# A change to a kernel

A Trainium2 kernel in raw Bass. Each change is traced through the code before it is run; then its result is given, and at the end why.

## The inputs

From the reference program:

~~~python
D_MODEL = 1024
BATCH = 1
SEQ = 1024
DEPTH = 1
CHUNK = 64
HEAD_DIM = 64
N_HEADS_SB = 8
N_HEADS_FOX = 8
D_SB = N_HEADS_SB * HEAD_DIM
D_FOX = N_HEADS_FOX * HEAD_DIM
D_FF = 4 * D_MODEL
Q_BLOCK = 128
N_IN = 3 * D_SB + 3 * D_FOX + N_HEADS_FOX
N_MOD = 6
EPS = 1e-6
kernel_name = "hybrid_stickbreak_forgetting_adaln_block"
_drawn_inputs = setup_inputs
def setup_inputs(seed: int = 0) -> dict:
    key = jax.random.key(seed)
    ks = jax.random.split(key, 20)
    f32 = jnp.float32
    nrm = lambda k, shape, s: (jax.random.normal(k, shape, f32) * s)
    D = D_MODEL
    return {
        "x": nrm(ks[0], (BATCH, SEQ, D), 1.0),
        "c": nrm(ks[1], (BATCH, D), 1.0),
        "w_ada": nrm(ks[2], (DEPTH, D, N_MOD * D), 0.2 * D ** -0.5),
        "b_ada": nrm(ks[3], (DEPTH, N_MOD * D), 0.02),
        "g_mix": 1.0 + nrm(ks[4], (DEPTH, D), 0.02),
        "w_in": nrm(ks[5], (DEPTH, D, N_IN), D ** -0.5),
        "b_f": 3.0 + nrm(ks[6], (DEPTH, N_HEADS_FOX), 0.5),
        "w_gate": nrm(ks[7], (DEPTH, D, 2 * D), D ** -0.5),
        "b_gate": nrm(ks[8], (DEPTH, 2 * D), 0.02),
        "w_out_sb": nrm(ks[9], (DEPTH, D_SB, D), D_SB ** -0.5),
        "w_out_fox": nrm(ks[10], (DEPTH, D_FOX, D), D_FOX ** -0.5),
        "w_o": nrm(ks[11], (DEPTH, D, D), D ** -0.5),
        "g_mlp": 1.0 + nrm(ks[12], (DEPTH, D), 0.02),
        "w_ff1": nrm(ks[13], (DEPTH, D, D_FF), D ** -0.5),
        "b_ff1": nrm(ks[14], (DEPTH, D_FF), 0.02),
        "w_ff2": nrm(ks[15], (DEPTH, D_FF, D), D_FF ** -0.5),
        "b_ff2": nrm(ks[16], (DEPTH, D), 0.02),
        "g_final": 1.0 + nrm(ks[17], (D,), 0.02),
    }
def setup_inputs(seed=0):
    import zlib
    import numpy as np
    out = dict(_drawn_inputs(seed))
    spreads = {}
    factors = {'g_mix': 8.0,
     'b_f': 5.929,
     'b_gate': 21.994,
     'g_mlp': 8.0,
     'b_ff1': 8.0,
     'b_ff2': 200.0,
     'g_final': 24.266}
    for name, (base, spread) in spreads.items():
        noise = np.random.default_rng([zlib.crc32(name.encode()), seed]).standard_normal(out[name].shape)
        drawn = base * np.exp(spread * noise) if base else spread * noise
        out[name] = __import__('jax').numpy.asarray(drawn.astype(out[name].dtype))
    for name, factor in factors.items():
        out[name] = (out[name] * factor).astype(out[name].dtype)
    return out
~~~

## The kernel

This version passes the check below. Parts that the changes do not touch are left out, as marked.

~~~python
from contextlib import ExitStack
import concourse.bass as bass
from concourse import mybir
P = 128
D = 1024
T = 1024
KT = D // P
HALF = 512
HEADS = 8
DH = 64
D_MIX = HEADS * DH
D_FF = 4 * D
N_MOD = 6
QB = T // P
# ... lines 15 to 19 left out
FF_CHUNKS = 4
# ... lines 21 to 26 left out
COL_GMIX, COL_GMLP, COL_BGATE, COL_BFF1, COL_C, COL_GFIN, COL_BFF2, COL_BADA = 0, 8, 16, 32, 64, 72, 80, 88
# ... lines 28 to 31 left out
DONE_WO = DONE_MERGE + 4 * KT
DONE_FF = DONE_WO + 2 * KT
FREE_F, FREE_ITER = 2, 4
FREE_MERGE = FREE_F + 2 * PAIRS * FREE_ITER
# ... lines 36 to 41 stand in the diff
USE_FF = (USE_WO[0] + KT // 2, USE_WO[1] + KT // 2)
V_CHUNKS = 2
def chunks_of(u):
    first = V_CHUNKS
    for w in range(u):
        first += 1 if w % QB < 4 else 2
    return list(range(first, first + (1 if u % QB < 4 else 2)))
# ... lines 49 to 51 left out
def build_block(nc, x, c, w_ada, b_ada, g_mix, w_in, b_f, w_gate, b_gate, w_out_sb, w_out_fox,
# ... lines 53 to 56 left out
    ada_t, in_t, gate_t, wo_t, ff1_t = map(tiles_of, (w_ada, w_in, w_gate, w_o, w_ff1))
# ... lines 58 to 63 left out
    KB = 1024
    R1, R2, R3, R4, R5, R6 = (base + n * KB for n in (0, 64, 128, 160, 184, 196))
    R7 = base + 204 * KB
    def at(name, offset, shape, dtype):
        return nc.alloc_sbuf_tensor_at(name, shape, dtype, offset=offset)
    h1 = [at(f"h1_{s}", R1 + n * 32 * KB, [P, KT, T], F32R) for n, s in enumerate(("hi", "lo"))]
    o_split = [at(f"o_{s}", R1 + n * 32 * KB, [P, KT, T], F32R) for n, s in enumerate(("hi", "lo"))]
    h2 = [at(f"h2_{s}", R1 + n * 32 * KB, [P, KT, T], F32R) for n, s in enumerate(("hi", "lo"))]
    ada_first = at("ada_first", R1, [P, 2 * KT, D], F32)
    y_nat = at("y_nat", R1, [P, QB, D], F32)
    gain_row = at("gain_row", R1 + 32 * KB, [P, D], F32)
# ... lines 75 to 81 stand in the diff
    q_lo = [at(f"q_lo{h}", R2 + (8 + 4 * h) * KB, [P, T], F32R) for h in range(2)]
    k_st = [at(f"k_st{h}", R2 + (16 + 4 * h) * KB, [P, T], F32R) for h in range(2)]
    v_st = at("v_st", R2 + 24 * KB, [P, QB, 2, 2, DH], F32R)
    prob = at("prob", R2 + 32 * KB, [P, 2, T], F32)
    surv = at("surv", R2 + 40 * KB, [P, 2, T], F32)
    wT = [at(f"wT_{s}", R2 + (48 + 8 * n) * KB, [P, QB, 2 * P], F32R) for n, s in enumerate(("hi", "lo"))]
    f_abs = at("f_abs", R2 + 40 * KB, [HEADS, T], F32)
    f_log = at("f_log", R2 + 44 * KB, [HEADS, T], F32)
    f_cum = at("f_cum", R2 + 48 * KB, [HEADS, T], F32)
    f_rest = at("f_rest", R2 + 52 * KB, [HEADS, T], F32)
# ... lines 92 to 94 left out
    xT = at("xT", R3, [P, KT, T], F32)
    mixed = at("mixed", R3, [P, KT, T], F32)
    res = at("res", R3, [P, KT, T], F32)
    w_raw = [at(f"w_raw{b}", R4 + 4 * b * KB, [P, KT, P], F32) for b in range(2)]
    w_hi = [at(f"w_hi{b}", R4 + (8 + 4 * b) * KB, [P, KT, P], F32R) for b in range(2)]
    w_lo = [at(f"w_lo{b}", R4 + (16 + 4 * b) * KB, [P, KT, P], F32R) for b in range(2)]
    ada = at("ada", R5, [P, 2, D], F32)
    ada_sum = at("ada_sum", R5 + 8 * KB, [P, D], F32)
    q_f = [at(f"q_f{h}", R5 + 4 * h * KB, [6, T], BF16) for h in range(2)]
# ... lines 104 to 110 stand in the diff
    fold = at("fold", R6 + 4 * KB, [P, 2 * P], F32)
    x_again = at("x_again", R6 + 4 * KB, [P, 2, HALF], F32)
    norm_b = at("norm_b", R6, [P, 2, T], F32)
    relu = at("relu", R6, [P, 2, HALF], F32)
    relu_sq = at("relu_sq", R6 + 4 * KB, [P, 2, HALF], F32)
    y_st = at("y_st", R6, [P, 2, T], F32)
    spot = [R7]
    def small(name, shape, dtype):
        n = 1
        for s in shape[1:]:
            n *= s
        t = at(name, spot[0], shape, dtype)
        spot[0] += (n * (2 if dtype == BF16 else 4) + 31) // 32 * 32
        assert spot[0] <= nc.sbuf_usable_end
        return t
    ident = small("ident", [P, P], F32)
    ones = small("ones", [P, P], F32)
    ident_b = small("ident_b", [P, P], BF16)
    mask_b = [small(f"mask_b{m}", [P, P], BF16) for m in range(2)]
    cols = small("cols", [P, PACK1 + PACK2], F32)
    mod = small("mod", [P, N_MOD * KT], F32)
    g_sc = [small(f"g_sc{n}", [P, KT], F32) for n in range(2)]
    gt_b = small("gt_b", [P, KT], F32)
    w_f_raw = small("w_f_raw", [P, KT, HEADS], F32)
# ... lines 135 to 144 stand in the diff
    inv_sum = small("inv_sum", [P, 2], F32)
    with ExitStack() as ctx:
        ps = ctx.enter_context(nc.psum_tensor("ps", [P, 8, HALF], F32))
        scores = [ps[:, 2 * s:2 * s + 2, :].rearrange("p a b -> p (a b)") for s in range(2)]
        sem = lambda name: ctx.enter_context(nc.semaphore(name))
        consts_made = sem("consts_made")
        identity_made = sem("identity_made")
# ... lines 152 to 157 stand in the diff
        ada_used, ada_summed, mod_made, mod_derived = (sem(n) for n in ("ada_used", "ada_summed", "mod_made", "mod_derived"))
        x_turned, x_kept_act, x_kept_dve, x_saved = (sem(n) for n in ("x_turned", "x_kept_act", "x_kept_dve", "x_saved"))
        squared, sq_summed, stats_done, root_done, rstd_made = (
            sem(n) for n in ("squared", "sq_summed", "stats_done", "root_done", "rstd_made"))
        normed, h_hi, h_ready = sem("normed"), sem("h_hi"), sem("h_ready")
        w_loaded = [sem(f"w_loaded{b}") for b in range(2)]
        hi_split = [sem(f"hi_split{b}") for b in range(2)]
        w_split = [sem(f"w_split{b}") for b in range(2)]
        f_w_loaded, f_w_split = sem("f_w_loaded"), sem("f_w_split")
        dense_done, dense_free = sem("dense_done"), sem("dense_free")
        f_step_dve, f_step_act, f_stored, f_loaded, f_ones = (
            sem(n) for n in ("f_step_dve", "f_step_act", "f_stored", "f_loaded", "f_ones"))
        v_copied, k_hi_done, q_hi_done = sem("v_copied"), sem("k_hi_done"), sem("q_hi_done")
        scores_ready, scores_used = sem("scores_ready"), sem("scores_used")
        scanned, max_ready, inv_ready, probs_ready = (sem(n) for n in ("scanned", "max_ready", "inv_ready", "probs_ready"))
        tp_done, tp_hi, tp_free = sem("tp_done"), sem("tp_hi"), sem("tp_free")
        av_done, av_folded, av_free = sem("av_done"), sem("av_folded"), sem("av_free")
        gate_done, gate_copied = sem("gate_done"), sem("gate_copied")
        gate_saved = [sem(f"gate_saved{b}") for b in range(2)]
        gate_back = [sem(f"gate_back{b}") for b in range(2)]
        o_hi_done, o_ready = sem("o_hi_done"), sem("o_ready")
        gate_on, merge_mul, merge_sum, merge_hi = (sem(n) for n in ("gate_on", "merge_mul", "merge_sum", "merge_hi"))
        x_back = [sem(f"x_back{b}") for b in range(2)]
        act_free, hid_hi, relu_squared, hid_ready = (sem(n) for n in ("act_free", "hid_hi", "relu_squared", "hid_ready"))
        gain_loaded, y_turned, y_kept, out_saved = (sem(n) for n in ("gain_loaded", "y_turned", "y_kept", "out_saved"))
        y_scaled = [sem(f"y_scaled{b}") for b in range(2)]
        block = ctx.enter_context(nc.Block())
        @block.sync
        def _(sp):
            for r, v in ((COL_GMIX, g_mix), (COL_GMLP, g_mlp), (COL_BGATE, b_gate), (COL_BFF1, b_ff1),
                         (COL_C, c), (COL_GFIN, g_final.rearrange("(l d) -> l d", l=1)), (COL_BFF2, b_ff2)):
                src = rows_of(v)
                sp.dma_start(pack1[r:r + src.shape[0], :], src).then_inc(small_loaded, 16)
            sp.dma_start(pack2[:, :], rows_of(b_ada)).then_inc(small_loaded, 16)
# ... lines 192 to 203 stand in the diff
                for hf in (1, 0):
                    sp.dma_start(w_raw[b][:, 4 * hf:4 * hf + 4, :], parts[hf]).then_inc(w_loaded[b], 16)
            halves = lambda w, col: [w[:, 0:4, bass.ds(col, P)], w[:, 4:8, bass.ds(col, P)]]
            def pair_loads(G, k_col, q_col, v_col, fox):
                load_w(0, 3 * G, halves(in_t, k_col))
# ... lines 209 to 211 left out
                load_w(1, 2 * G, halves(in_t, q_col))
# ... lines 213 to 215 left out
                else:
                    sp.wait_ge(f_stored, 16)
                    sp.wait_ge(f_ones, 4)
                    sp.wait_ge(scores_ready, UNITS * G)
# ... lines 220 to 256 left out
        def _(pool):
# ... lines 258 to 272 left out
            def split(b, use):
                one = ones[:, :].unsqueeze(1).broadcast_to([P, 4, P])
                pool.wait_ge(w_loaded[b], 32 * use + 32)
                for hf in range(2):
                    raw = w_raw[b][:, 4 * hf:4 * hf + 4, :]
                    hi = w_hi[b][:, 4 * hf:4 * hf + 4, :]
                    lo = w_lo[b][:, 4 * hf:4 * hf + 4, :]
                    nc.gpsimd.tensor_tensor(hi, raw, one, ALU.mult).then_inc(hi_split[b], 1)
                    pool.wait_ge(hi_split[b], 2 * use + hf + 1)
                    nc.gpsimd.tensor_tensor(lo, raw, hi.bitcast(F32), ALU.subtract).then_inc(w_split[b], 1)
            pool.wait_ge(f_w_loaded, 16)
            pool.wait_ge(consts_made, 2)
            nc.gpsimd.tensor_tensor(w_f_hi[:, :, :], w_f_raw[:, :, :], ones[:, 0:HEADS].unsqueeze(1).broadcast_to([P, KT, HEADS]),
                                    ALU.mult).then_inc(f_w_split, 1)
# ... lines 287 to 294 stand in the diff
                split(0, 3 * G + 1)
                pool.wait_ge(dense_done, done + 4)
                split(1, 2 * G + 1)
                pool.wait_ge(dense_done, done + 6)
                split(0, 3 * G + 2)
                pool.wait_ge(gate_done, START + 4 * G + 2)
                split(1, 2 * G + 2)
                pool.wait_ge(gate_done, START + 4 * G + 4)
                split(0, 3 * G + 3)
# ... lines 304 to 311 left out
            with pool.Fori(0, FF_CHUNKS * KT) as n:
                for b in range(2):
                    pool.wait_ge(dense_done, DONE_FF - 2 + 2 * (2 * n + b))
                    split(b, USE_FF[b] + n)
        @block.tensor
        def _(pe):
            pe.sem_inc(gate_done, START)
            pe.sem_inc(av_done, START)
            def three(dst, b, k, rhs, cols_, start, stop, w=None):
                hi, lo = w or (w_hi[b], w_lo[b])
                pe.matmul(dst, hi[:, k, :], rhs[0][:, k, cols_], start=start, stop=False)
# ... lines 323 to 330 stand in the diff
                        pe.wait_ge(*ready(k))
                    for hf in range(2):
# ... lines 333 to 343 stand in the diff
            pe.transpose(ps[:, 6, PACK1:PACK1 + PACK2], pack2[:, :], ident[0:PACK2, 0:PACK2]).then_inc(pack_turned, 1)
            for t in range(QB):
                pe.wait_ge(x_loaded[t], 16)
                if t >= 2:
                    pe.wait_ge(x_kept_act, t - 1)
                    pe.wait_ge(x_kept_dve, t - 1)
                for k in range(KT):
                    mm = pe.transpose(ps[:, 2 * (t % 2) + k // 4, P * (k % 4):P * (k % 4) + P],
# ... lines 352 to 365 stand in the diff
                for hf in range(2):
                    mm = three(ps[0:HEADS, 2 + hf, :], None, k, h1, halves[hf], k == 0, k == KT - 1, (w_f_hi, w_f_lo))
                    if k == KT - 1:
                        mm.then_inc(dense_done, 1)
            def attend(G, fox):
                pe.wait_ge(scores_used, START + UNITS * G)
                dense(0, 3 * G, h1, 0)
                pe.wait_ge(dense_free, FREE_F + FREE_ITER * G)
                dense(1, 2 * G, h1, 2)
# ... lines 375 to 378 left out
                def turn(idx, blocks, src):
# ... lines 380 to 383 left out
                    for n, blk in enumerate(blocks):
                        mm = pe.transpose(ps[:, 4 + idx % 2, P * n:P * n + P], src[:, P * blk:P * blk + P], ident[:, :])
# ... lines 386 to 390 left out
                def score(u):
# ... lines 392 to 400 left out
                    for c0 in range(0, n, HALF):
# ... lines 402 to 409 left out
                        mm = pe.matmul(dst, q_lo[h][:, qs], k_st[h][:, ks], start=False, stop=True)
# ... lines 411 to 416 left out
                def values(u):
# ... lines 418 to 422 left out
                    for kb in range(i + 1):
                        q0 = P if kb == i else 0
                        for s in range(2):
                            mm = pe.matmul(ps[:, 6, q0:2 * P], v_st[:, kb, h, :, :].rearrange("p a d -> p (a d)"),
                                           wT[s][:, kb, q0:2 * P], start=(kb == 0 and s == 0), stop=(kb == i and s == 1))
                    mm.then_inc(av_done, 1)
                def gate_step(s):
# ... lines 430 to 433 left out
                    use = 2 * G + 1 if tile == 0 else 3 * G + 2
# ... lines 435 to 438 left out
                    if quarter % 2 == 0:
                        pe.wait_ge(w_split[b], START + 2 * use + quarter // 2 + 1)
                    for k in (2 * quarter, 2 * quarter + 1):
                        mm = three(ps[:, 7, :], b, k, h1, halves[hf], k == 0, k == KT - 1)
                    if k == KT - 1:
                        mm.then_inc(gate_done, 1)
                for s in range(STEPS):
                    if s < UNITS:
                        score(s)
# ... lines 448 to 454 stand in the diff
                        turn_probs(s - 2)
                    gate_step(s - GATE_LAG)
            with pe.Fori(0, PAIRS) as G:
# ... lines 458 to 464 left out
            with pe.Fori(0, KT // 2) as n:
                for b in range(2):
                    pe.wait_ge(dense_free, FREE_MERGE - 2 + 2 * (2 * n + b))
                    for k in range(KT):
# ... lines 469 to 471 left out
                        for hf in range(2):
                            mm = three(ps[:, 4 * b + 2 * (k // 4) + hf, :], b, k, o_split, halves[hf],
                                       k % 4 == 0, k % 4 == 3)
                            if k % 4 == 3:
                                mm.then_inc(dense_done, 1)
            with pe.Fori(0, KT // 2) as n:
# ... lines 478 to 486 stand in the diff
                pe.wait_ge(h_ready, KT + k + 1)
                for b in range(2):
                    if k % 4 == 0:
                        pe.wait_ge(w_split[b], START + 2 * USE_FF[b] + k // 4 + 1)
                    for hf in range(2):
                        mm = three(ps[:, 2 * b + hf, :], b, k, h2, halves[hf], k == 0, k == KT - 1)
                        if k == KT - 1:
# ... lines 494 to 507 stand in the diff
                for b in range(2):
                    ff2_tile(0, n, b)
            with pe.Fori(1, FF_CHUNKS - 1) as ch:
                with pe.Fori(0, KT // 2) as n:
                    ff1_pair(ch, n)
                with pe.Fori(0, KT // 2) as n:
                    for b in range(2):
                        ff2_tile(ch, n, b)
            LAST = FF_CHUNKS - 1
            with pe.Fori(0, KT // 2) as n:
                ff1_pair(LAST, n)
            def turn_back(tile, b):
                pe.wait_ge(dense_free, FREE_LAST + 2 * tile + 2)
                pe.wait_ge(y_kept, START + 2 * tile - 2 * b)
                for t in range(QB):
                    mm = pe.transpose(ps[:, 4 + 2 * b + t // 4, P * (t % 4):P * (t % 4) + P],
                                      y_st[:, b, P * t:P * t + P], ident[:, :])
# ... lines 525 to 543 stand in the diff
            act.sem_inc(gate_copied, START)
            for b in range(2):
                act.sem_inc(gate_saved[b], 16 * START)
            A = nc.scalar.activation
            halves = [slice(0, HALF), slice(HALF, T)]
# ... lines 549 to 553 left out
            def norm_hi(which, k, tmp, h):
                act.wait_ge(normed, KT * which + k + 1)
                A(h[0][:, k, :], tmp, ACT.Identity,
                  bias=mod[:, 3 * KT * which + k:3 * KT * which + k + 1]).then_inc(h_hi, 1)
            act.wait_ge(consts_made, 6)
            for t in range(QB):
# ... lines 560 to 571 stand in the diff
            act.wait_ge(x_kept_act, QB)
            act.wait_ge(x_kept_dve, QB)
            act.dma_start(xT_dram.rearrange("k p t -> p k t"), xT[:, :, :]).then_inc(x_saved, 16)
            act.wait_ge(dense_done, DONE_F)
            A(f_abs[:, :], ps[0:HEADS, 2:4, :].rearrange("p a b -> p (a b)"), ACT.Abs,
              bias=bf_col[:, 0:1]).then_inc(f_step_act, 1)
            act.wait_ge(f_step_act, 1)
            A(f_abs[:, :], f_abs[:, :], ACT.Exp, scale=-1.0).then_inc(f_step_act, 1)
            act.wait_ge(f_step_act, 2)
            A(f_abs[:, :], f_abs[:, :], ACT.Ln, bias=ones[0:HEADS, 0:1]).then_inc(f_step_act, 1)
            act.wait_ge(f_step_dve, 8)
            act.dma_start(fparts_dram, f_parts[:, :, :]).then_inc(f_stored, 16)
            def attend(G, fox):
                done = DONE_F + DONE_ITER * G
                for hf in range(2):
                    act.wait_ge(dense_done, done + hf + 1)
                    A(k_st[0][0:DH, halves[hf]], ps[0:DH, hf, :], ACT.Copy)
                    A(k_st[1][DH:P, halves[hf]], ps[DH:P, hf, :], ACT.Copy).then_inc(k_hi_done, 1)
# ... lines 590 to 629 left out
                def scores_out(u):
# ... lines 631 to 635 left out
                    if fox:
                        act.wait_ge(max_ready, UNITS * (G - PAIRS) + u + 1)
                        A(prob[:, u % 2, 0:n], z, ACT.Exp, bias=neg_max[:, u % 2:u % 2 + 1],
                          accum_out=row_sum[:, u % 2:u % 2 + 1]).then_inc(scores_used, 1)
# ... lines 640 to 670 left out
            def merge_pair(n, last):
                for b in range(2):
                    act.wait_ge(gate_back[b], 16 * n + 16)
                    carry()
                    for m in range(2):
                        A(gates[:, b, m, :], gates[:, b, m, :], ACT.Sigmoid,
                          bias=cols[:, bass.ds(COL_BGATE + KT * m + 2 * n + b, 1)]).then_inc(gate_on, 1)
# ... lines 678 to 688 left out
            act.wait_ge(dense_free, FREE_MERGE)
# ... lines 690 to 693 left out
            def square(n):
                if n >= 2:
                    act.wait_ge(sq_summed, n - 1)
                A(sq_b[:, n % 2, :], res[:, n // 2, halves[n % 2]], ACT.Square).then_inc(squared, 1)
            act.wait_ge(x_saved, 16)
            for k in range(KT):
                for hf in range(2):
                    act.wait_ge(dense_free, FREE_WO - 1 + 2 * k + hf if k else FREE_WO)
                    act.dma_start(x_again[:, hf, :], xT_dram[k, :, halves[hf]]).then_inc(x_back[hf], 16)
                if k:
                    for hf in range(2):
                        square(2 * (k - 1) + hf)
# ... lines 706 to 714 stand in the diff
            with act.Fori(0, FF_CHUNKS) as ch:
                with act.Fori(0, KT) as n:
                    for hf in range(2):
                        act.wait_ge(dense_done, DONE_FF + 4 * KT * ch + 2 * n + hf + 1)
                        act.wait_ge(hid_ready, START + 2 * KT * ch + 2 * n + hf)
                        carry()
                        A(relu[:, hf, :], ps[:, bass.ds(2 * (n % 2) + hf, 1), :].rearrange("p a t -> p (a t)"), ACT.Relu,
                          bias=cols[:, bass.ds(COL_BFF1 + KT * ch + n, 1)]).then_inc(act_free, 1)
                        act.wait_ge(act_free, KT + 2 * KT * ch + 2 * n + hf + 1)
                        carry()
                        A(hid[0][:, bass.ds(n, 1), halves[hf]].rearrange("p a t -> p (a t)"), relu[:, hf, :],
                          ACT.Square).then_inc(hid_hi, 1)
            act.wait_ge(dense_done, DONE_FF + 4 * KT * (FF_CHUNKS - 1) + 2 * KT)
            act.dma_start(gain_row[:, :], g_final.rearrange("(l d) -> l d", l=1).partition_broadcast(P)
                          ).then_inc(gain_loaded, 16)
            with act.Fori(0, KT // 2) as n:
                for b in range(2):
                    for hf in range(2):
# ... lines 733 to 744 stand in the diff
            dve.sem_inc(tp_free, START)
            dve.sem_inc(hid_ready, START)
# ... lines 747 to 765 stand in the diff
                                ALU.add).then_inc(mod_made, 1)
            def add_square(n):
                dve.wait_ge(squared, n + 1)
                half = ss_b[:, halves[n % 2]]
                if n < 2:
                    ins = V.tensor_copy(half, sq_b[:, n % 2, :])
                else:
# ... lines 773 to 778 stand in the diff
                                       in1=h[0][:, k, :].bitcast(F32), op0=ALU.add, op1=ALU.subtract).then_inc(h_ready, 1)
            dve.wait_ge(pack_turned, 1)
            V.tensor_copy(cols[:, :], ps[:, 6, 0:PACK1 + PACK2]).then_inc(cols_made, 1)
            for t in range(QB):
                dve.wait_ge(x_turned, 2 * t + 2)
# ... lines 784 to 797 stand in the diff
                                   op0=ALU.add, op1=ALU.mult).then_inc(mod_derived, 1)
# ... lines 799 to 813 stand in the diff
            V.tensor_scalar(f_log[:, 0:HALF], fl[:, 0:HALF], bf_col[:, 0:1], 0.0, ALU.add, ALU.min).then_inc(dense_free, 1)
            V.tensor_scalar(f_log[:, HALF:T], fl[:, HALF:T], bf_col[:, 0:1], 0.0, ALU.add, ALU.min).then_inc(dense_free, 1)
            dve.wait_ge(dense_free, FREE_F)
# ... lines 817 to 819 left out
            V.tensor_tensor_scan(f_cum[:, :], f_log[:, :], ones[0:HEADS, 0:1].to_broadcast([HEADS, T]), 0.0,
                                 ALU.add, ALU.mult).then_inc(f_step_dve, 1)
# ... lines 822 to 926 left out
            with dve.Fori(0, KT // 2) as n:
                for b in range(2):
                    for hf in range(2):
                        step = 4 * n + 2 * b + hf
                        sb, fox = (gates[:, b, m, halves[hf]] for m in range(2))
                        for m, g in enumerate((sb, fox)):
                            dve.wait_ge(gate_on, 4 * n + 2 * b + m + 1)
                            dve.wait_ge(dense_done, DONE_MERGE + 8 * n + 4 * b + 2 * m + hf + 1)
                            V.tensor_tensor(g, ps[:, 4 * b + 2 * m + hf, :], g, ALU.mult).then_inc(merge_mul, 1)
                        dve.wait_ge(merge_mul, 2 * step + 2)
                        V.tensor_tensor(sb, sb, fox, ALU.add).then_inc(merge_sum, 1)
                        dve.wait_ge(merge_hi, step + 1)
                        V.tensor_tensor(merged[1][:, bass.ds(2 * n + b, 1), halves[hf]].rearrange("p a t -> p (a t)"), sb,
                                        merged[0][:, bass.ds(2 * n + b, 1), halves[hf]].rearrange("p a t -> p (a t)").bitcast(F32),
                                        ALU.subtract).then_inc(dense_free, 1)
            for k in range(KT):
                for hf in range(2):
                    dve.wait_ge(dense_done, DONE_WO + 2 * k + hf + 1)
                    dve.wait_ge(x_back[hf], 16 * k + 16)
                    V.scalar_tensor_tensor(out=res[:, k, halves[hf]], in0=ps[:, 2 * (k % 2) + hf, :],
                                           scalar=mod[:, 2 * KT + k:2 * KT + k + 1], in1=x_again[:, hf, :],
                                           op0=ALU.mult, op1=ALU.add).then_inc(dense_free, 1)
                if k:
                    add_square(2 * k - 2)
# ... lines 951 to 965 stand in the diff
            dve.wait_ge(act_free, KT)
            def hidden(ch):
                with dve.Fori(0, KT) as n:
                    for hf in range(2):
                        step = 2 * KT * ch + 2 * n + hf
                        dve.wait_ge(act_free, KT + step + 1)
                        V.tensor_tensor(relu_sq[:, hf, :], relu[:, hf, :], relu[:, hf, :], ALU.mult).then_inc(relu_squared, 1)
                        dve.wait_ge(relu_squared, step + 1)
                        dve.wait_ge(hid_hi, step + 1)
                        V.tensor_tensor(hid[1][:, bass.ds(n, 1), halves[hf]].rearrange("p a t -> p (a t)"), relu_sq[:, hf, :],
                                        hid[0][:, bass.ds(n, 1), halves[hf]].rearrange("p a t -> p (a t)").bitcast(F32),
                                        ALU.subtract).then_inc(hid_ready, 1)
            def residual(ch, n, b, out_tile=None):
                for hf in range(2):
                    step = 2 * KT * ch + 4 * n + 2 * b + hf
                    dve.wait_ge(dense_done, DONE_FF + 4 * KT * ch + 2 * KT + 4 * n + 2 * b + hf + 1)
                    dve.wait_ge(dense_free, FREE_FF - 2 * KT + step + 1)
                    tile = res[:, bass.ds(2 * n + b, 1), halves[hf]].rearrange("p a t -> p (a t)")
                    V.scalar_tensor_tensor(out=tile if out_tile is None else out_tile[:, halves[hf]], in0=ps[:, 2 * b + hf, :],
                                           scalar=mod[:, bass.ds(5 * KT + 2 * n + b, 1)], in1=tile,
                                           op0=ALU.mult, op1=ALU.add).then_inc(dense_free, 1)
# ... lines 987 to 993 left out
            def sum_squares(tile, first=False):
                for hf in range(2):
                    n = 2 * tile + hf
                    dve.wait_ge(squared, 2 * KT + n + 1)
                    dve.wait_ge(sq_summed, 2 * KT + n - 1)
                    half = ss_b[:, halves[hf]]
                    if first:
                        V.tensor_copy(half, sq_b[:, hf, :]).then_inc(sq_summed, 1)
                    else:
                        V.tensor_tensor(half, half, sq_b[:, hf, :], ALU.add).then_inc(sq_summed, 1)
            def keep(tile, b):
                for hf in range(2):
                    dve.wait_ge(y_turned, 2 * tile + hf + 1)
                    V.tensor_tensor(y_nat[:, 4 * hf:4 * hf + 4, bass.ds(P * tile, P)],
                                    ps[:, 4 + 2 * b + hf, :].rearrange("p (t d) -> p t d", d=P),
# ... lines 1009 to 1032 stand in the diff
    import numpy as np
    import concourse.bacc as bacc
    from concourse.bass_utils import run_bass_kernel_spmd
    nc = bacc.Bacc("TRN2", target_bir_lowering=False, num_devices=1)
# ... lines 1037 to 1046 left out
~~~

## The check

Each version is built for the chip and then run in the instruction-level simulator with its race detector on. The run must end, and the outputs must be finite and agree with the reference within bounds. A version can fail by a data race, a semaphore race, a deadlock, NaN or inf, wrong values, a read of memory that it has not written, or a refusal by the build. The simulator fills memory that was never written with NaN and refuses most reads of bytes that still belong to an earlier tile.

## Change 1, to the kernel above

~~~diff
--- before.py
+++ after.py
@@ -36,6 +36,7 @@
 FREE_WO = FREE_MERGE + 2 * KT
 FREE_FF = FREE_WO + 2 * KT
 FREE_LAST = FREE_FF + 2 * KT * (FF_CHUNKS - 1)
+ADA_FIRST = KT + KT // 2
 START = 1
 USE_MERGE = (3 * 2 * PAIRS, 2 * 2 * PAIRS)
 USE_WO = (USE_MERGE[0] + KT // 2, USE_MERGE[1] + KT // 2)
@@ -75,7 +76,7 @@
     x_in = at("x_in", R2, [P, KT, T], F32)
     x_scaled = at("x_scaled", R2, [P, KT, T], F32)
     sq_a = at("sq_a", R2 + 32 * KB, [P, 2, D], F32)
-    diag = at("diag", R2 + 40 * KB, [P, QB, P], F32)
+    diag_a = at("diag_a", R2 + 40 * KB, [P, QB, P], F32)
     pack1 = at("pack1", R2 + 48 * KB, [PACK1, P], F32)
     pack2 = at("pack2", R2 + 49 * KB, [PACK2, P], F32)
     q_hi = [at(f"q_hi{h}", R2 + 4 * h * KB, [P, T], F32R) for h in range(2)]
@@ -104,7 +105,7 @@
     k_f = [at(f"k_f{h}", R5 + (4 * h + 2) * KB, [6, T], BF16) for h in range(2)]
     gates = at("gates", R5, [P, 2, 2, T], F32)
     ss_b = at("ss_b", R5, [P, T], F32)
-    rstd_b = at("rstd_b", R5 + 4 * KB, [P, T], F32)
+    diag_b = at("diag_b", R5 + 4 * KB, [P, QB, P], F32)
     sq_b = at("sq_b", R5 + 8 * KB, [P, 2, HALF], F32)
     gate_st = at("gate_st", R6, [P, 2, HALF], F32)
     vT = at("vT", R6, [P, T], F32)
@@ -135,10 +136,8 @@
     w_f_hi = small("w_f_hi", [P, KT, HEADS], F32R)
     w_f_lo = small("w_f_lo", [P, KT, HEADS], F32R)
     eps_col = small("eps_col", [P, 1], F32)
-    rms_a = small("rms_a", [P, QB], F32)
-    rstd_a = small("rstd_a", [P, QB], F32)
-    rms_c = small("rms_c", [P, QB], F32)
-    rstd_c = small("rstd_c", [P, QB], F32)
+    rms = [small(f"rms{n}", [P, QB], F32) for n in range(3)]
+    rstd = [small(f"rstd{n}", [P, QB], F32) for n in range(3)]
     bf_col = small("bf_col", [HEADS, 1], F32)
     neg_max = small("neg_max", [P, 2], F32)
     row_sum = small("row_sum", [P, 2], F32)
@@ -152,6 +151,7 @@
         small_loaded = sem("small_loaded")
         x_loaded = [sem(f"x_loaded{t}") for t in range(QB)]
         x_squared, diag_made, rstd_spread = sem("x_squared"), sem("diag_made"), sem("rstd_spread")
+        ada_times_c, ada_part = sem("ada_times_c"), sem("ada_part")
         ada_in = [sem(f"ada_in{j}") for j in range(KT)]
         pack_turned, cols_made = sem("pack_turned"), sem("cols_made")
         ada_loaded = [sem(f"ada_loaded{b}") for b in range(2)]
@@ -192,12 +192,12 @@
             sp.dma_start(bf_col[:, :], b_f.rearrange("l h -> h l")).then_inc(small_loaded, 16)
             for t in range(KT):
                 sp.dma_start(x_in[:, t, :], x_rows[t]).then_inc(x_loaded[t], 16)
+            sp.dma_start(w_f_raw[:, :, :], in_t[:, :, 6 * D_MIX:6 * D_MIX + HEADS]).then_inc(f_w_loaded, 16)
             for j in range(KT):
                 m, k = 1 - 2 * j // KT, 2 * j % KT
                 sp.dma_start(ada_first[:, 2 * j:2 * j + 2, :], ada_t[:, k:k + 2, D * m:D * m + D]).then_inc(ada_in[j], 16)
-            sp.dma_start(w_f_raw[:, :, :], in_t[:, :, 6 * D_MIX:6 * D_MIX + HEADS]).then_inc(f_w_loaded, 16)
             def load_ada(m, k):
-                sp.wait_ge(ada_used, KT * m + k - 1)
+                sp.wait_ge(ada_used, ADA_FIRST + KT * (m - 2) + k - 1)
                 sp.dma_start(ada[:, k % 2, :], ada_t[:, k, bass.ds(D * m, D)]).then_inc(ada_loaded[k % 2], 16)
             def load_w(b, use, parts):
                 sp.wait_ge(w_split[b], START + 2 * use)
@@ -287,8 +287,14 @@
             pool.wait_ge(f_w_split, 1)
             nc.gpsimd.tensor_tensor(w_f_lo[:, :, :], w_f_raw[:, :, :], w_f_hi[:, :, :].bitcast(F32),
                                     ALU.subtract).then_inc(f_w_split, 1)
+            for k in range(1, KT // 2):
+                pool.wait_ge(ada_times_c, k + 1)
+                if k > 1:
+                    pool.wait_ge(ada_part, k - 1)
+                nc.gpsimd.tensor_tensor(ada_first[:, KT, :], ada_first[:, KT, :], ada_first[:, KT + k, :],
+                                        ALU.add).then_inc(ada_part, 1)
+            split(1, 0)
             split(0, 0)
-            split(1, 0)
             with pool.Fori(0, 2 * PAIRS) as G:
                 done = DONE_F + DONE_ITER * G
                 pool.wait_ge(dense_done, done + 2)
@@ -323,8 +329,10 @@
                 pe.matmul(dst, hi[:, k, :], rhs[1][:, k, cols_], start=False, stop=False)
                 return pe.matmul(dst, lo[:, k, :], rhs[0][:, k, cols_], start=False, stop=stop)
             halves = [slice(0, HALF), slice(HALF, T)]
-            def dense(b, use, rhs, bank, ready=None):
+            def dense(b, use, rhs, bank, ready=None, midway=None):
                 for k in range(KT):
+                    if k == KT // 2 and midway is not None:
+                        midway()
                     if k % 4 == 0:
                         pe.wait_ge(w_split[b], START + 2 * use + k // 4 + 1)
                     if ready is not None:
@@ -333,11 +341,22 @@
                         mm = three(ps[:, bank + hf, :], b, k, rhs, halves[hf], k == 0, k == KT - 1)
                         if k == KT - 1:
                             mm.then_inc(dense_done, 1)
-            def ada_total(m):
-                pe.wait_ge(ada_used, KT * (m + 1))
+            def ada_total(steps):
+                pe.wait_ge(ada_used, steps)
                 for n in range(KT):
                     mm = pe.matmul(ps[:, 6, n:n + 1], ada_sum[:, P * n:P * n + P], ones[:, 0:1], start=True, stop=True)
                 mm.then_inc(ada_summed, 1)
+            def token_sums():
+                for t in range(QB):
+                    mm = pe.matmul(ps[:, 0, t:t + 1], ss_b[:, P * t:P * t + P], ones[:, 0:1], start=True, stop=True)
+                mm.then_inc(stats_done, 1)
+            def spread_rstd(which):
+                diag = (diag_a, diag_b)[which]
+                for t in range(QB):
+                    pe.wait_ge(diag_made, QB * which + t + 1)
+                    mm = pe.matmul(ps[:, 4 + t // 4, P * (t % 4):P * (t % 4) + P], ones[:, :], diag[:, t, :],
+                                   start=True, stop=True)
+                mm.then_inc(rstd_spread, 1)
             pe.wait_ge(consts_made, 6)
             pe.wait_ge(small_loaded, 16 * 9)
             pe.transpose(ps[:, 6, 0:PACK1], pack1[:, :], ident[0:PACK1, 0:PACK1])
@@ -352,14 +371,16 @@
                                       x_in[:, t, P * k:P * k + P], ident[:, :])
                     if k % 4 == 3:
                         mm.then_inc(x_turned, 1)
-            pe.wait_ge(diag_made, QB)
-            for t in range(QB):
-                mm = pe.matmul(ps[:, 4 + t // 4, P * (t % 4):P * (t % 4) + P], ones[:, :], diag[:, t, :], start=True, stop=True)
-            mm.then_inc(rstd_spread, 1)
+            spread_rstd(0)
             pe.wait_ge(cols_made, 1)
-            ada_total(0)
+            ada_total(KT)
             pe.wait_ge(mod_made, 1)
-            ada_total(1)
+            pe.wait_ge(ada_used, ADA_FIRST)
+            pe.wait_ge(ada_part, KT // 2 - 1)
+            for n in range(KT):
+                pe.matmul(ps[:, 6, n:n + 1], ada_sum[:, P * n:P * n + P], ones[:, 0:1], start=True, stop=False)
+                mm = pe.matmul(ps[:, 6, n:n + 1], ada_first[:, KT, P * n:P * n + P], ones[:, 0:1], start=False, stop=True)
+            mm.then_inc(ada_summed, 1)
             pe.wait_ge(f_w_split, 2)
             for k in range(KT):
                 pe.wait_ge(h_ready, k + 1)
@@ -448,7 +469,7 @@
                     if s == 1:
                         turn_values()
                     if s == 2 and not fox:
-                        ada_total(G + 2)
+                        ada_total(ADA_FIRST + KT * (G + 1))
                     if s >= 3 and s % 2 == 0:
                         values(s - 3)
                     if 2 <= s < UNITS + 2:
@@ -478,9 +499,9 @@
                 for b in range(2):
                     pe.wait_ge(dense_free, FREE_WO - 2 + 2 * (2 * n + b))
                     dense(b, USE_WO[b] + n, merged, 2 * b, ready=lambda k: (dense_free, FREE_MERGE + 2 * k + 2))
-            for hf in range(2):
-                pe.wait_ge(sq_summed, 2 * KT - 1 + hf)
-                pe.matmul(ps[:, 4 + hf, :], ones[:, :], ss_b[:, halves[hf]], start=True, stop=True).then_inc(stats_done, 1)
+            pe.wait_ge(sq_summed, 2 * KT)
+            token_sums()
+            spread_rstd(1)
             for b in range(2):
                 pe.wait_ge(dense_free, FREE_FF)
             for k in range(KT):
@@ -494,14 +515,14 @@
                             mm.then_inc(dense_done, 1)
             def ff1_pair(ch, n):
                 for b in range(2):
-                    pe.wait_ge(dense_free, FREE_FF + 2 * KT * ch)
+                    pe.wait_ge(dense_free, FREE_FF - 2 + 2 * KT * ch + 2 * b)
                     pe.wait_ge(act_free, KT - 2 + 2 * KT * ch + 2 * (2 * n + b))
                     dense(b, USE_FF[b] + KT * ch + n, h2, 2 * b)
-            def ff2_tile(ch, n, b):
+            def ff2_tile(ch, n, b, midway=None):
                 pe.wait_ge(dense_free, FREE_FF - 2 + 2 * KT * ch + 2 * (2 * n + b))
                 pe.wait_ge(act_free, KT + 2 * KT * ch + 14 + 2 * b)
                 dense(b, USE_FF[b] + KT * ch + KT // 2 + n, hid, 2 * b,
-                      ready=lambda k: (hid_ready, START + 2 * KT * ch + 2 * k + 2))
+                      ready=lambda k: (hid_ready, START + 2 * KT * ch + 2 * k + 2), midway=midway)
             with pe.Fori(1, KT // 2) as n:
                 ff1_pair(0, n)
             with pe.Fori(0, KT // 2) as n:
@@ -525,19 +546,14 @@
                     if t % 4 == 3:
                         mm.then_inc(y_turned, 1)
             def last_pair(n, first):
-                ff2_tile(LAST, n, 0)
-                if not first:
-                    turn_back(2 * n - 1, 1)
-                ff2_tile(LAST, n, 1)
-                turn_back(2 * n, 0)
+                ff2_tile(LAST, n, 0, None if first else lambda: turn_back(2 * n - 1, 1))
+                ff2_tile(LAST, n, 1, lambda: turn_back(2 * n, 0))
             last_pair(0, True)
             with pe.Fori(1, KT // 2) as n:
                 last_pair(n, False)
             turn_back(KT - 1, 1)
             pe.wait_ge(sq_summed, 4 * KT)
-            for t in range(QB):
-                mm = pe.matmul(ps[:, 0, t:t + 1], ss_b[:, P * t:P * t + P], ones[:, 0:1], start=True, stop=True)
-            mm.then_inc(stats_done, 1)
+            token_sums()
         @block.scalar
         def _(act):
             act.sem_inc(scores_used, START)
@@ -560,12 +576,17 @@
                 act.wait_ge(x_loaded[t], 16)
                 if t >= 2:
                     act.wait_ge(x_squared, t - 1)
-                A(sq_a[:, t % 2, :], x_in[:, t, :], ACT.Square, accum_out=rms_a[:, t:t + 1]).then_inc(x_squared, 1)
+                A(sq_a[:, t % 2, :], x_in[:, t, :], ACT.Square, accum_out=rms[0][:, t:t + 1]).then_inc(x_squared, 1)
                 act.wait_ge(x_turned, 2 * t + 1)
                 A(xT[:, 0:KT // 2, P * t:P * t + P], ps[:, 2 * (t % 2), :].rearrange("p (k t) -> p k t", t=P),
                   ACT.Copy).then_inc(x_kept_act, 1)
             act.wait_ge(x_squared, QB)
-            A(rms_a[:, :], rms_a[:, :], ACT.Sqrt, bias=eps_col[:, 0:1], scale=1.0 / D).then_inc(root_done, 1)
+            A(rms[0][:, :], rms[0][:, :], ACT.Sqrt, bias=eps_col[:, 0:1], scale=1.0 / D).then_inc(root_done, 1)
+            act.wait_ge(cols_made, 1)
+            for k in range(KT // 2):
+                act.wait_ge(ada_in[KT // 2 + k // 2], 16)
+                A(ada_first[:, KT + k, :], ada_first[:, KT + k, :], ACT.Copy, scale=cols[:, COL_C + k:COL_C + k + 1]
+                  ).then_inc(ada_times_c, 1)
             act.wait_ge(mod_made, 2)
             for k in range(KT):
                 norm_hi(0, k, x_scaled[:, k, :], h1)
@@ -706,9 +727,8 @@
             for hf in range(2):
                 act.wait_ge(dense_free, FREE_WO + 2 * (KT - 1) + hf + 1)
                 square(2 * (KT - 1) + hf)
-            for hf in range(2):
-                act.wait_ge(stats_done, hf + 1)
-                A(rstd_b[:, halves[hf]], ps[:, 4 + hf, :], ACT.Sqrt, bias=eps_col[:, 0:1], scale=1.0 / D).then_inc(root_done, 1)
+            act.wait_ge(stats_done, 1)
+            A(rms[1][:, :], ps[:, 0, 0:QB], ACT.Sqrt, bias=eps_col[:, 0:1], scale=1.0 / D).then_inc(root_done, 1)
             for k in range(KT):
                 norm_hi(1, k, norm_b[:, k % 2, :], h2)
                 A(res[:, k, :], res[:, k, :], ACT.Identity, bias=gt_b[:, k:k + 1]).then_inc(act_free, 1)
@@ -733,12 +753,12 @@
                         act.wait_ge(dense_free, FREE_LAST + 4 * n + 2 * b + hf + 1)
                         act.wait_ge(sq_summed, 2 * KT + 4 * n + 2 * b + hf - 1)
                         A(sq_b[:, hf, :], y_st[:, b, halves[hf]], ACT.Square).then_inc(squared, 1)
-            act.wait_ge(stats_done, 3)
-            A(rms_c[:, :], ps[:, 0, 0:QB], ACT.Sqrt, bias=eps_col[:, 0:1], scale=1.0 / D).then_inc(root_done, 1)
-            act.wait_ge(rstd_made, 4)
+            act.wait_ge(stats_done, 2)
+            A(rms[2][:, :], ps[:, 0, 0:QB], ACT.Sqrt, bias=eps_col[:, 0:1], scale=1.0 / D).then_inc(root_done, 1)
+            act.wait_ge(rstd_made, 3)
             act.wait_ge(y_kept, START + 2 * KT)
             for t in range(1, QB, 2):
-                A(y_nat[:, t, :], y_nat[:, t, :], ACT.Copy, scale=rstd_c[:, t:t + 1]).then_inc(y_scaled[1], 1)
+                A(y_nat[:, t, :], y_nat[:, t, :], ACT.Copy, scale=rstd[2][:, t:t + 1]).then_inc(y_scaled[1], 1)
         @block.vector
         def _(dve):
             dve.sem_inc(av_free, START)
@@ -747,19 +767,20 @@
             dve.sem_inc(y_kept, START)
             V = nc.vector
             halves = [slice(0, HALF), slice(HALF, T)]
-            def ada_add(order, k, tile):
+            spread = ps[:, 4:6, :].rearrange("p a b -> p (a b)")
+            def ada_add(k, tile, before, first):
                 ck = cols[:, COL_C + k:COL_C + k + 1]
-                if k == 0:
+                if first:
                     V.tensor_scalar(ada_sum[:, :], tile, ck, None, ALU.mult).then_inc(ada_used, 1)
                 else:
-                    dve.wait_ge(ada_used, KT * order + k)
+                    dve.wait_ge(ada_used, before)
                     V.scalar_tensor_tensor(out=ada_sum[:, :], in0=tile, scalar=ck, in1=ada_sum[:, :],
                                            op0=ALU.mult, op1=ALU.add).then_inc(ada_used, 1)
             def ada_step(m, k):
                 dve.wait_ge(ada_loaded[k % 2], 16 * (KT // 2 * (m - 2) + k // 2) + 16)
                 if k == 0:
                     dve.wait_ge(ada_summed, m)
-                ada_add(m, k, ada[:, k % 2, :])
+                ada_add(k, ada[:, k % 2, :], ADA_FIRST + KT * (m - 2) + k, k == 0)
             def mod_cols(m, order=None):
                 dve.wait_ge(ada_summed, (m if order is None else order) + 1)
                 V.tensor_tensor(mod[:, bass.ds(KT * m, KT)], ps[:, 6, 0:KT], cols[:, bass.ds(COL_BADA + KT * m, KT)],
@@ -773,6 +794,13 @@
                     dve.wait_ge(sq_summed, n - 1)
                     ins = V.tensor_tensor(half, half, sq_b[:, n % 2, :], ALU.add)
                 ins.then_inc(sq_summed, 1)
+            def invert(which):
+                dve.wait_ge(root_done, which + 1)
+                V.reciprocal(rstd[which][:, :], rms[which][:, :]).then_inc(rstd_made, 1)
+                dve.wait_ge(rstd_made, which + 1)
+            def diagonals(which, diag):
+                for t in range(QB):
+                    V.tensor_scalar(diag[:, t, :], ident[:, :], rstd[which][:, t:t + 1], None, ALU.mult).then_inc(diag_made, 1)
             def rest(which, k, tmp, h):
                 dve.wait_ge(h_hi, KT * which + k + 1)
                 V.scalar_tensor_tensor(out=h[1][:, k, :], in0=tmp, scalar=mod[:, 3 * KT * which + k:3 * KT * which + k + 1],
@@ -784,14 +812,12 @@
                 V.tensor_copy(xT[:, KT // 2:KT, P * t:P * t + P], ps[:, 2 * (t % 2) + 1, :].rearrange("p (k t) -> p k t", t=P)
                               ).then_inc(x_kept_dve, 1)
             dve.wait_ge(cols_made, 1)
-            dve.wait_ge(root_done, 1)
-            V.reciprocal(rstd_a[:, :], rms_a[:, :]).then_inc(rstd_made, 1)
-            dve.wait_ge(rstd_made, 1)
-            for t in range(QB):
-                V.tensor_scalar(diag[:, t, :], ident[:, :], rstd_a[:, t:t + 1], None, ALU.mult).then_inc(diag_made, 1)
             for k in range(KT):
+                if k == 2:
+                    invert(0)
+                    diagonals(0, diag_a)
                 dve.wait_ge(ada_in[k // 2], 16)
-                ada_add(0, k, ada_first[:, k, :])
+                ada_add(k, ada_first[:, k, :], k, k == 0)
             mod_cols(1, order=0)
             dve.wait_ge(mod_made, 1)
             V.scalar_tensor_tensor(out=g_sc[0][:, :], in0=mod[:, KT:2 * KT], scalar=1.0, in1=cols[:, COL_GMIX:COL_GMIX + KT],
@@ -799,15 +825,26 @@
             dve.wait_ge(mod_derived, 1)
             dve.wait_ge(rstd_spread, 1)
             dve.wait_ge(x_kept_act, QB)
-            spread = ps[:, 4:6, :].rearrange("p a b -> p (a b)")
-            for k in range(KT):
-                dve.wait_ge(ada_in[KT // 2 + k // 2], 16)
-                ada_add(1, k, ada_first[:, KT + k, :])
+            def x_scale(k):
                 V.scalar_tensor_tensor(out=x_scaled[:, k, :], in0=xT[:, k, :], scalar=g_sc[0][:, k:k + 1], in1=spread,
                                        op0=ALU.mult, op1=ALU.mult).then_inc(normed, 1)
+            def shift_add(k):
+                dve.wait_ge(ada_in[KT // 2 + k // 2], 16)
+                ada_add(k, ada_first[:, KT + k, :], KT + k - KT // 2, k == KT // 2)
+            for k in range(3):
+                x_scale(k)
+            shift_add(4)
+            shift_add(5)
+            x_scale(3)
+            shift_add(6)
+            shift_add(7)
+            for k in range(4, KT - 1):
+                x_scale(k)
             mod_cols(0, order=1)
             dve.wait_ge(mod_made, 2)
-            for k in range(KT):
+            rest(0, 0, x_scaled[:, 0, :], h1)
+            x_scale(KT - 1)
+            for k in range(1, KT):
                 rest(0, k, x_scaled[:, k, :], h1)
             fl = ps[0:HEADS, 2:4, :].rearrange("p a b -> p (a b)")
             dve.wait_ge(f_step_act, 1)
@@ -951,15 +988,14 @@
                     add_square(2 * k - 1)
             add_square(2 * KT - 2)
             add_square(2 * KT - 1)
-            for hf in range(2):
-                dve.wait_ge(root_done, 2 + hf)
-                V.reciprocal(rstd_b[:, halves[hf]], rstd_b[:, halves[hf]]).then_inc(rstd_made, 1)
-            dve.wait_ge(rstd_made, 3)
+            invert(1)
+            diagonals(1, diag_b)
+            dve.wait_ge(rstd_spread, 2)
             for k in range(KT):
                 if k >= 2:
                     dve.wait_ge(h_ready, KT + k - 1)
                 V.scalar_tensor_tensor(out=norm_b[:, k % 2, :], in0=res[:, k, :], scalar=g_sc[1][:, k:k + 1],
-                                       in1=rstd_b[:, :], op0=ALU.mult, op1=ALU.mult).then_inc(normed, 1)
+                                       in1=spread, op0=ALU.mult, op1=ALU.mult).then_inc(normed, 1)
                 if k:
                     rest(1, k - 1, norm_b[:, (k - 1) % 2, :], h2)
             rest(1, KT - 1, norm_b[:, (KT - 1) % 2, :], h2)
@@ -1009,24 +1045,21 @@
                                     gain_row[:, bass.ds(P * tile, P)].unsqueeze(1).broadcast_to([P, 4, P]),
                                     ALU.mult).then_inc(y_kept, 1)
             def last_pair(n, first):
+                if not first:
+                    keep(2 * n - 1, 1)
                 residual(FF_CHUNKS - 1, n, 0, y_st[:, 0, :])
-                if not first:
-                    sum_squares(2 * n - 1)
-                    keep(2 * n - 1, 1)
-                residual(FF_CHUNKS - 1, n, 1, y_st[:, 1, :])
                 sum_squares(2 * n, first)
                 keep(2 * n, 0)
+                residual(FF_CHUNKS - 1, n, 1, y_st[:, 1, :])
+                sum_squares(2 * n + 1)
             last_pair(0, True)
             with dve.Fori(1, KT // 2) as n:
                 last_pair(n, False)
-            sum_squares(KT - 1)
             keep(KT - 1, 1)
-            dve.wait_ge(root_done, 4)
-            V.reciprocal(rstd_c[:, :], rms_c[:, :]).then_inc(rstd_made, 1)
-            dve.wait_ge(rstd_made, 4)
+            invert(2)
             dve.wait_ge(y_kept, START + 2 * KT)
             for t in range(0, QB, 2):
-                V.tensor_scalar(y_nat[:, t, :], y_nat[:, t, :], rstd_c[:, t:t + 1], None, ALU.mult).then_inc(y_scaled[0], 1)
+                V.tensor_scalar(y_nat[:, t, :], y_nat[:, t, :], rstd[2][:, t:t + 1], None, ALU.mult).then_inc(y_scaled[0], 1)
 _INS = ["x", "c", "w_ada", "b_ada", "g_mix", "w_in", "b_f", "w_gate", "b_gate", "w_out_sb", "w_out_fox",
         "w_o", "g_mlp", "w_ff1", "b_ff1", "w_ff2", "b_ff2", "g_final"]
 def kernel(**inputs):
~~~

### Trace

1. The diff in order, without judgement.
- Constants: `ADA_FIRST = 12`.
- SBUF names: `diag` becomes `diag_a` (R2+40K), `rstd_b` becomes `diag_b` (R5+4K, 4 KiB), and `rms`/`rstd` become lists of three.
- Semaphores: `ada_times_c` and `ada_part` are new.
- Sync: the `w_f_raw` load moves ahead of the `ada_first` loads; `load_ada` gets a new threshold.
- Pool: adds of `ada_first[9..11]` into `[8]`; `split(1, 0)` now precedes `split(0, 0)`.
- PE: `midway` in `dense`; `ada_total(steps)`; `token_sums` (bank 0); `spread_rstd` (banks 4, 5); paired matmuls into bank 6; a looser `ff1_pair` wait; `turn_back` inside `ff2_tile`.
- ACT: four in-place scalings of `ada_first`; one Sqrt per statistic.
- DVE: `invert`, `diagonals`, the interleaved `x_scale`/`shift_add`, and a new order in `last_pair`.

2. Space. The small tiles in bytes: ident and ones 1024, `ident_b` 256, masks 512, cols 136*4 = 544, mod 192, `g_sc` 64, `gt_b` 32, three `w_f` 768, eps 32, six statistics 192, `bf_col`, `neg_max`, `row_sum`, `inv_sum` 128. The sum is 3744, against 3680 before. R7 is base + 208896, so the end is base + 212640; 208 KiB is 212992. The value of `base` is left out; the growth is only 64 bytes.

3. Can the shift rows be summed wrongly? `ada_first[2j]` holds m=1 for j 0..3 and m=0 for j 4..7, so row KT+k is m=0, row k. ACT waits `ada_in[4 + k // 2]` and `cols_made`, then scales rows 8..11 by c columns 0..3. Pool at k=1 waits `ada_times_c` 2, so rows 8 and 9 are ready; at k=2 it waits 3 and `ada_part` 1; at k=3 it waits 4 and 2. DVE covers rows 12..15 with c columns 4..7. All eight rows are counted once.

4. Counts of `ada_used`. The scale pass gives 8. `shift_add(4)` overwrites `ada_sum` without a wait of its own, but `mod_cols(1, order=0)` already waited for `ada_summed` 1, so PE has read the old sum. `shift_add(5)` waits 9, and (7) waits 11; the total is 12 = `ADA_FIRST`. For m=2, k=0 begins at 12, k=1 waits 13, and `ada_total(20)` at G=0 matches. `load_ada(2, 0)` waits 11 and `(2, 2)` waits 13, the use of slot 0. The `ada` buffer lies in R5 and `ada_first` in R1, so the earlier first load hits nothing live.

5. The bank 6 pairs: each column n does `start=True, stop=False` then `start=False, stop=True`. The Trainium skill's PSUM page says `first_mm` clears the bits of the whole bank on the written quadrants; could that break a group? Each group closes before the next starts, and cleared bits leave data alone. The old columns were read before `mod_made` 1, which PE waits for. PE also waits `ada_used` 12 and `ada_part` 3.

6. `h1` overlays `ada_first`. `rest(0, k)` writes `h1[1][:, k]` at R1+32K+4k, which is row 8+k. Could PE or Pool still read rows 8..11? DVE waits `mod_made` 2, which follows `ada_summed` 2, which follows `ada_part` 3 and `ada_used` 12. ACT writes `h1[0]` only after `mod_made` 2. Every reader is behind.

7. `x_scaled` overlays `x_in`. ACT's squares end before `root_done` 1, which `invert(0)` waits for; the transposes end before `x_turned` 16. The order `rest(0, 0)`, then `x_scale(7)`: `rest` needs `h_hi` 1, which needs `normed` 1 and `mod_made` 2, both given earlier. ACT's k=7 waits `normed` 8, which comes next. No cycle. DVE's own `xT` copies precede `diag_made` 8, which leads to `rstd_spread`.

8. The start chain: `diagonals(0)` now stands after two `ada_add`s, which need only `ada_in[0]` and `cols_made`. `root_done` comes from ACT before its new `cols_made` wait, so PE's `spread_rstd(0)` is reached. ACT's scalings need only loads and `cols`, so Pool reaches its splits.

9. Can `split(1, 0)` first deadlock? Sync issues `load_w(0, 0)`, then lines 209 to 211, left out, then `load_w(1, 0)`. `load_w(1, 0)` itself waits only for START. The loop already runs `split(1, 2G+2)` before `split(0, 3G+3)` with sync loading in the order 0 then 1, so the left-out lines tolerate this order for G of 1 and up. For G=0 they cannot be seen; a load of ada rows 0 or 1 there would need at most `ada_used` 12, which needs no split. A small doubt stays.

10. Middle norm. PE waits `sq_summed` 16, so all sixteen `add_square`s and every residual read of banks 0..3 are over. `token_sums` writes bank 0 columns 0..7 and makes `stats_done` 1; ACT makes `root_done` 2; `invert(1)` makes `rstd_made` 2; diagonals 9..16; banks 4 and 5; `rstd_spread` 2. FF1 writes bank 0 only after `h_ready`, which follows ACT's read. `diag_b` lies on gates[0][1], whose last read is in the merge, before the WO matmuls finish. `scalar_tensor_tensor` takes `spread` as its only PSUM tensor, which the PSUM page allows.

11. `ff1_pair` waits `FREE_FF - 2 + 16*ch + 2*b`. Chunk ch-1 ends with tile 6 (b=0), reaching FREE_FF + 16ch - 2, then tile 7 at FREE_FF + 16ch. Banks 0, 1 need the first and banks 2, 3 the second. Exact; the relu readers are under `act_free`.

12. Last pair, n=0: PE does `ff2_tile` 0, then tile 1 with `turn_back(0, 0)` halfway, which needs dense_free FREE_LAST+2 and `y_kept` START. DVE does residual 0, sums, keep 0 and residual 1. DVE's residual 0 does not need tile 1, so the halfway wait ends.
For n=1: tile 2 starts at FREE_LAST+2; halfway, `turn_back(1, 1)` needs FREE_LAST+4 (residual 1, done) and START+0. DVE keeps 1, then residual 2. Tile 3 halfway: FREE_LAST+6 and START+4, meaning tiles 0 and 1 kept; DVE kept 1 first. It holds.
n=3 ends with `turn_back(7, 1)`: FREE_LAST+16 and START+12, tiles 0..5 kept, done.

13. Buffers there: residual 2n+1 rewrites `y_st[1]` after keep 2n-1 waited its turn and after `sum_squares(2n-1)` waited the squares. `y_st[0]` is alike. Transposes go to banks 4..7 while the open sums are in 0..3, so no bits of an open group are cleared. ACT's squares wait `sq_summed` two back, and the DVE order remains tile order.

14. Final counts: `sq_summed` 32, `stats_done` 2, `root_done` 3, `rstd_made` 3, all matching the waits. `sq_summed` 32 also follows the last bank 0 read.

15. Weighing: no fault is found. The riskiest new access is DVE and ACT writing `h1` over `ada_first[8..11]`, closed by `pe.wait_ge(ada_part, KT // 2 - 1)` ahead of `ada_summed` 2. What remains is the unseen sync lines and the space at `base`. The forecast is a pass.

Verdict before the run: it passes the check (chance of passing: 85 in 100).

### Result

The version passed the check.

## Why change 1 passed

A near version failed with a data race:

~~~text
PsumBankConflict: PSUM bank conflict (core 0): PE WRITE(ps) and the earlier DVE READ(ps) both use PSUM bank 6, partitions 0-31, and nothing orders them: the earlier instruction is DVE instruction #1141 and engine PE is only synchronized with DVE instructions through #1140.
Prior Instruction I-7045 : DVE TensorTensor wait:S[y_turned]>=15 out=[dt.float32@y_nat_56_set+896:[[8192, 128], [1024, 4], [1, 128]]] in=[dt.float32@ps_set+3072:[[4096, 128], [1, 512]], dt.float32@gain_row_57_set+896:[[1024, 128], [0, 4], [1, 128]]] op=AluOpType.mult  update:S[y_kept]++1
[cut]
~~~

From that version to this one:

~~~diff
--- before.py
+++ after.py
@@ -349,5 +349,5 @@
             def token_sums():
                 for t in range(QB):
-                    mm = pe.matmul(ps[:, 6, t:t + 1], ss_b[:, P * t:P * t + P], ones[:, 0:1], start=True, stop=True)
+                    mm = pe.matmul(ps[:, 0, t:t + 1], ss_b[:, P * t:P * t + P], ones[:, 0:1], start=True, stop=True)
                 mm.then_inc(stats_done, 1)
             def spread_rstd(which):
@@ -729,5 +729,5 @@
                 square(2 * (KT - 1) + hf)
             act.wait_ge(stats_done, 1)
-            A(rms[1][:, :], ps[:, 6, 0:QB], ACT.Sqrt, bias=eps_col[:, 0:1], scale=1.0 / D).then_inc(root_done, 1)
+            A(rms[1][:, :], ps[:, 0, 0:QB], ACT.Sqrt, bias=eps_col[:, 0:1], scale=1.0 / D).then_inc(root_done, 1)
             for k in range(KT):
                 norm_hi(1, k, norm_b[:, k % 2, :], h2)
@@ -755,5 +755,5 @@
                         A(sq_b[:, hf, :], y_st[:, b, halves[hf]], ACT.Square).then_inc(squared, 1)
             act.wait_ge(stats_done, 2)
-            A(rms[2][:, :], ps[:, 6, 0:QB], ACT.Sqrt, bias=eps_col[:, 0:1], scale=1.0 / D).then_inc(root_done, 1)
+            A(rms[2][:, :], ps[:, 0, 0:QB], ACT.Sqrt, bias=eps_col[:, 0:1], scale=1.0 / D).then_inc(root_done, 1)
             act.wait_ge(rstd_made, 3)
             act.wait_ge(y_kept, START + 2 * KT)
~~~

The place that could most easily have broken is the final `token_sums()`. After `turn_back(KT - 1, 1)` PE waits only `pe.wait_ge(sq_summed, 4 * KT)`, and DVE runs `sum_squares` of tile 7 before `keep(KT - 1, 1)`. So `sq_summed` 32 says nothing of that `keep`, which reads `ps[:, 4 + 2 * b + hf, :]`, banks 6 and 7.

The line that keeps this right is `ps[:, 0, t:t + 1]` in `token_sums`. Bank 0's last earlier reader is the `residual` of tile 6, half 0. It is covered by `pe.wait_ge(dense_free, FREE_LAST + 2 * tile + 2)`, which is FREE_LAST+16 at tile 7 and counts all sixteen residual halves.

The near version wrote `ps[:, 6, t:t + 1]`. Its message names a PE write against I-7045, a DVE TensorTensor on bank 6 waiting `y_turned` >= 15. Since 2*7+0+1 = 15, that is `keep` of tile 7, half 0. PE was synchronized through #1140, likely the last `sq_summed` addition, and the read is #1141.

The deciding rule is in the message: two engines may not use one PSUM bank unordered. The Trainium skill's PSUM page says the same per bank and 32-partition quadrant, whatever the columns.

The trace in hindsight. The forecast was right. Step 14 decided it: "`sq_summed` 32 also follows the last bank 0 read". Recounted, this holds: ACT's last square waits `dense_free` FREE_LAST+16, so the sum cannot outrun the residual of tile 6. Step 12 gives FREE_LAST+16 directly. One step slips: step 15 has ACT as well as DVE writing `h1` over `ada_first[8..11]`, but only DVE's `rest` writes `h1[1]`, which lies on rows 8 to 15, while ACT's `norm_hi` writes `h1[0]`, on rows 0 to 7. The order it cites still holds, and the other steps stand. Step 15 ranked `h1` over `ada_first` as riskiest; the near version's run points at the final sums instead. Steps 2 and 9 rested on left-out lines (`base`, the `pair_loads` lines); the pass settles both for the build and the simulator. A run on a chip: not run.

To carry over. When a PSUM result is computed by a helper shared between phases, check at each call which other engine may still be reading that bank, and whether the wait before the write counts that read or only an earlier instruction on the same engine.
